# A change to a kernel

A Trainium2 kernel in Tile. Each change is traced through the code before it is run; then its result is given, and at the end why.

## The inputs

From the reference program:

~~~python
D_MODEL = 2048
BATCH = 1
SEQ = 256
DEPTH = 2
N_REC = DEPTH // 2
N_ATTN = DEPTH - N_REC
LRU_WIDTH = D_MODEL
LRU_BLOCKS = 8
LRU_BLOCK_W = LRU_WIDTH // LRU_BLOCKS
CONV_WIDTH = 4
LRU_C = 8.0
HEAD_DIM = 64
N_HEADS = D_MODEL // HEAD_DIM
N_KV_HEADS = N_HEADS // 8
GROUP = N_HEADS // N_KV_HEADS
WINDOW = 128
BLOCK = 128
D_FF = ((8 * D_MODEL // 3 + 255) // 256) * 256
NORM_EPS = 1e-6
NEG_INF = -1e30
kernel_name = "yoco_rglru_swa_sink_hybrid"
_drawn_inputs = setup_inputs
def setup_inputs(seed: int = 0) -> dict:
    key = jax.random.key(seed)
    ks = jax.random.split(key, 24)
    f32 = jnp.float32
    def nrm(k, shape, fan_in):
        return jax.random.normal(k, shape, f32) * (fan_in ** -0.5)
    def gain(k, shape):
        return 1.0 + 0.02 * jax.random.normal(k, shape, f32)
    def bias(k, shape):
        return 0.01 * jax.random.normal(k, shape, f32)
    a8 = jax.random.uniform(ks[13], (N_REC, LRU_WIDTH), f32, 0.9, 0.999)
    s_lam = a8 ** (1.0 / LRU_C)
    lru_lambda = jnp.log(s_lam) - jnp.log1p(-s_lam)
    return {
        "x": jax.random.normal(ks[0], (BATCH, SEQ, D_MODEL), f32),
        "norm1_g": gain(ks[1], (DEPTH, D_MODEL)),
        "norm2_g": gain(ks[2], (DEPTH, D_MODEL)),
        "ffn_w_in": nrm(ks[3], (DEPTH, D_MODEL, 2 * D_FF), D_MODEL),
        "ffn_w_out": nrm(ks[4], (DEPTH, D_FF, D_MODEL), D_FF),
        "lru_w_in": nrm(ks[5], (N_REC, D_MODEL, 2 * LRU_WIDTH), D_MODEL),
        "lru_conv_w": nrm(ks[6], (N_REC, CONV_WIDTH, LRU_WIDTH), CONV_WIDTH),
        "lru_conv_b": bias(ks[7], (N_REC, LRU_WIDTH)),
        "lru_w_rg": nrm(ks[8], (N_REC, LRU_BLOCKS, LRU_BLOCK_W, LRU_BLOCK_W), LRU_BLOCK_W),
        "lru_b_rg": bias(ks[9], (N_REC, LRU_WIDTH)),
        "lru_w_ig": nrm(ks[10], (N_REC, LRU_BLOCKS, LRU_BLOCK_W, LRU_BLOCK_W), LRU_BLOCK_W),
        "lru_b_ig": bias(ks[11], (N_REC, LRU_WIDTH)),
        "lru_lambda": lru_lambda,
        "lru_w_out": nrm(ks[12], (N_REC, LRU_WIDTH, D_MODEL), LRU_WIDTH),
        "kv_norm_g": gain(ks[14], (D_MODEL,)),
        "w_kv": nrm(ks[15], (D_MODEL, 2 * N_KV_HEADS * HEAD_DIM), D_MODEL),
        "k_norm_g": gain(ks[16], (HEAD_DIM,)),
        "w_q": nrm(ks[17], (N_ATTN, D_MODEL, N_HEADS * HEAD_DIM), D_MODEL),
        "q_norm_g": gain(ks[18], (N_ATTN, HEAD_DIM)),
        "sinks": 0.5 * jax.random.normal(ks[19], (N_ATTN, N_HEADS), f32),
        "w_o": nrm(ks[20], (N_ATTN, N_HEADS * HEAD_DIM, D_MODEL), N_HEADS * HEAD_DIM),
    }
def setup_inputs(seed=0):
    import zlib
    import numpy as np
    out = dict(_drawn_inputs(seed))
    spreads = {}
    factors = {'norm1_g': 4.498,
     'norm2_g': 2.81,
     'lru_b_rg': 8.0,
     'lru_b_ig': 8.0,
     'kv_norm_g': 8.0,
     'k_norm_g': 8.0,
     'q_norm_g': 8.0,
     'sinks': 33.924}
    for name, (base, spread) in spreads.items():
        noise = np.random.default_rng([zlib.crc32(name.encode()), seed]).standard_normal(out[name].shape)
        drawn = base * np.exp(spread * noise) if base else spread * noise
        out[name] = __import__('jax').numpy.asarray(drawn.astype(out[name].dtype))
    for name, factor in factors.items():
        out[name] = (out[name] * factor).astype(out[name].dtype)
    return out
~~~

## The kernel

This version passes the check below. Parts that the changes do not touch are left out, as marked.

~~~python
import math
from collections import deque
from contextlib import ExitStack
import numpy as np
import concourse.bacc as bacc
import concourse.bass as bass
import concourse.tile as tile
from concourse import mybir
from concourse.bass_utils import run_bass_kernel_spmd
F32 = mybir.dt.float32
F32R = mybir.dt.float32r
AF = mybir.ActivationFunctionType
ALU = mybir.AluOpType
P = 128
D = 2048
T = 256
DFF = 5632
ND = D // P
NH = DFF // P
HD = 64
EPS = 1e-6
NEG = -1e30
GK = math.sqrt(2.0 / math.pi)
C_N1A, C_N2A, C_N1B, C_N2B, C_KVG = 0, 16, 32, 48, 64
C_CW, C_CB, C_BR, C_BI, C_LAM = 80, 144, 160, 176, 192
C_GK, C_GQ, C_SINK = 208, 209, 210
NPAR = 210 + 64
K_ONE, K_BLK, K_SEL0, K_SEL1, K_ID = 0, 128, 256, 384, 512
K_HS, K_MASK = 640, 642
NCON = 642 + 384
PAD = 152 + 32
class Val:
    def __init__(self, ap=None):
        self.ap = ap
        self.ready = False
class Trunk:
    LD = 4
    LC = 3
    ORDER = "x0 x1 x2 g0 x3 g1 y0 g2 g3 y1 g4 g5 y2 g6 g7 y3"
    NORM0 = 11
    NORM = 6
    MISC = 4
    SPARE = 500.0
    LATER = (740.0, 900.0, 1000.0)
    DEBT = 2500.0
    SYNC = (0, 1, 2)
    PLAIN = 4
    FAST = tuple(range(4, 21, 2))
    PAIRS = (0, 1, 2, 4, 5, 6, 7)
    EVEN = (0, 4)
    OWED = 9000.0
    BUSY = 780.0
    WORK = 37
    NEAR = 7
    MORE = 2800.0
    WARM = 30
    DVE_TICK = 640.0
    ACT_TICK = 800.0
    def __init__(self, ctx, tc, dram):
        self.tc, self.nc, self.d = tc, tc.nc, dram
        nc = self.nc
        const = ctx.enter_context(tc.tile_pool(name="const", bufs=1))
        psum = ctx.enter_context(tc.tile_pool(name="psum", bufs=1, space=bass.MemoryType.PSUM))
        self.par = const.tile([P, NPAR], F32, name="par")
        self.con = const.tile([P, NCON], F32, name="con")
        self.cc = const.tile([P, 32], F32, name="cc")
        self.rstd = [const.tile([P, T + 2], F32, name=f"rstd{i}") for i in range(2)]
        self.nm, self.nt = (const.tile([P, T + 2], F32, name=n) for n in ("nm", "nt"))
        self.r2 = const.tile([P, 2], F32, name="r2")
        self.rrs = [const.tile([P, 48], F32, name=f"rr{i}") for i in range(2)]
        self.zero = const.tile([P, P + T], F32R, name="zero")
        const.tile([P, PAD], F32, name="pad")
        self.raw = [const.tile([P, 1024], F32, name=f"raw{i}") for i in range(4)]
        self.hi = [const.tile([P, 1024], F32R, name=f"hi{i}") for i in range(4)]
        self.lo = [const.tile([P, 1024], F32R, name=f"lo{i}") for i in range(4)]
        self.tmps = deque(const.tile([P, T], F32, name=f"t{i}") for i in range(4))
        self.halves = deque(const.tile([P, T], F32, name=f"h{i}") for i in range(4))
        self.sq = deque(const.tile([P, T], F32, name=f"sq{i}") for i in range(3))
        self.acc = self.sq.popleft()
        self.whole = [deque((i, 0) for i in range(self.NEAR, self.WORK)), deque((i, 0) for i in range(self.NEAR))]
        self.stamp = 0
        self.tick = -2 * self.LD
        self.keep = False
        self.part = {(d, n): deque() for d in (F32, F32R) for n in (False, True)}
        self.spool = const
        for i in range(self.WORK):
            if i == self.NEAR:
                const.tile([P, 16], F32, name="step")
            const.tile([P, 4 * T], F32, tag=f"s{i}", name=f"s{i}")
        self.held = {}
        self.x, self.xt = [None] * 4, [None] * 4
        for i in range(4):
            self.place(i)
        self.dram = ctx.enter_context(tc.tile_pool(name="dram", bufs=1, space=bass.MemoryType.DRAM))
        self.away = {}
        self.sets = [[psum.tile([P, 512], F32, name=f"b{4 * i + j}") for j in range(4)] for i in range(2)]
        self.banks = deque(b for q in self.sets for b in q)
        self.misc = 0
        self.started = False
        self.jobs = []
        self.mixed = {}
        self.pend = deque()
        self.bg = deque()
        self.dve = 0.0
        self.act = 0.0
    def _n(self, ap):
        n = 1
        for s in ap.shape[1:]:
            n *= s
        return n
    def a(self, out, in_, func=AF.Copy, **kw):
        self.act += 100 + 0.833 * self._n(out)
        self.nc.scalar.activation(out, in_, func, **kw)
    def pe(self, ns):
        self.dve -= ns
        self.act -= ns
    def tt(self, out, a, b, op):
        self.dve += 69 + 1.042 * self._n(out)
        self.nc.vector.tensor_tensor(out, a, b, op)
    def stt(self, out, a, s, b, op0, op1):
        self.dve += 69 + 1.042 * self._n(out)
        self.nc.vector.scalar_tensor_tensor(out, a, s, b, op0, op1)
    def ts(self, out, a, s1, s2, op0, op1=None):
        self.dve += 69 + 0.6 * self._n(out)
        if op1 is None:
            self.nc.vector.tensor_scalar(out, a, s1, None, op0)
        else:
            self.nc.vector.tensor_scalar(out, a, s1, s2, op0, op1)
    def rcp(self, out, a):
        self.dve += 69 + 8.4 * self._n(out)
        self.nc.vector.reciprocal(out, a)
    def pool(self, dt, near):
        a, b = self.whole
        if near:
            return b or a
        if dt == F32 and a and b and not self.keep:
            return a if a[0][1] <= b[0][1] else b
        return a or b
    def double(self, dt=F32R, near=False):
        i, _ = self.pool(dt, near).popleft()
        s = self.spool.tile([P, 4 * T], dt, tag=f"s{i}", name=f"s{i}")
        self.held[id(s)] = (i, s)
        return s
    def place(self, i):
        n, _ = self.whole[0].pop() if self.tick < 0 else self.whole[1].popleft()
        s = self.spool.tile([P, 4 * T], F32, tag=f"s{n}", name=f"s{n}")
        self.held[id(s)] = (n, s)
        self.xt[i], self.x[i] = s, s[:, :].rearrange("p (f t) -> p f t", t=T)
    def park(self, i):
        self.away[i] = self.dram.tile([P, 4 * T], F32, name=f"away{self.tick}_{i}")
        self.nc.sync.dma_start(self.away[i][:, :], self.xt[i][:, :])
        self.free(self.xt[i])
    def fetch(self, i):
        self.place(i)
        self.nc.sync.dma_start(self.xt[i][:, :], self.away[i][:, :])
    def back(self, i):
        self.whole[i < self.NEAR].append((i, self.stamp))
    def halved(self, s):
        i, _ = self.held.pop(id(s))
        rec = {"i": i, "tile": s, "free": set()}
        out = []
        for h in range(2):
            v = s[:, 2 * T * h:2 * T * h + 2 * T]
            self.held[id(v)] = (rec, h, v)
            out.append(v)
        return out
    def slot(self, dt=F32R, near=False):
        part = self.part[dt, near]
        q = self.pool(dt, near)
        if part and (not q or part[0][2] <= q[0][1]):
            rec, h, _ = part.popleft()
            rec["free"].discard(h)
            v = rec["tile"][:, 2 * T * h:2 * T * h + 2 * T]
            self.held[id(v)] = (rec, h, v)
            return v
        at = q[0][1]
        a, b = self.halved(self.double(dt, near))
        rec = self.held.pop(id(b))[0]
        rec["near"] = near
        rec["free"].add(1)
        part.appendleft((rec, 1, at))
        return a
    def room_for(self, dt=F32R):
        return len(self.part[dt, False]) + 2 * self.spare()
    def spare(self):
        return sum(map(len, self.whole))
    def free(self, s):
        self.stamp += 1
        rec = self.held.pop(id(s))
        if len(rec) == 2:
            self.back(rec[0])
            return
        rec, h, v = rec
        part = self.part[v.dtype, rec.get("near", False)]
        rec["free"].add(h)
        if len(rec["free"]) == 2:
            mate = next(q for q in part if q[0] is rec)
            part.remove(mate)
            self.back(rec["i"])
        else:
            part.append((rec, h, self.stamp))
    def half(self):
        if self.halves:
            return self.halves.popleft()
        s = self.slot(F32)
        h = s[:, 0:T]
        self.held[id(h)] = (s, h)
        return h
    def free_half(self, h):
        if id(h) in self.held:
            self.free(self.held.pop(id(h))[0])
        else:
            self.halves.append(h)
    def t(self):
        b = self.tmps.popleft()
        self.tmps.append(b)
        return b
    def bank(self):
        return self.banks.popleft()
    def bank4(self):
        for q in self.sets:
            if all(any(b is c for c in self.banks) for b in q):
                for b in q:
                    self.drop(b)
                self.sets.remove(q)
                self.sets.append(q)
                return list(q)
        return [self.bank() for _ in range(4)]
    def drop(self, b):
        self.banks = deque(c for c in self.banks if c is not b)
    def free_bank(self, b):
        self.banks.append(b)
    def room(self):
        return self.misc < self.MISC and self.banks
    def mbank(self):
        self.misc += 1
        return self.banks.popleft()
    def free_mbank(self, b):
        self.misc -= 1
        self.banks.append(b)
    def spawn(self, gen):
        self.bg.append([self.tick, gen])
    def _step(self, task):
        try:
            w = next(task[1])
            if w:
                task[0] = self.tick + w
            return True
        except StopIteration:
            self.bg.remove(task)
            return False
    def run_bg(self):
        self.dve = min(max(self.dve - self.DVE_TICK, -self.SPARE), self.DEBT)
        self.act = min(max(self.act - self.ACT_TICK, -self.SPARE), self.DEBT)
        while self.dve < self.DVE_TICK and self.act < self.ACT_TICK:
            task = next((t for t in self.bg if t[0] <= self.tick), None)
            if task is None:
                break
            self._step(task)
    def half_tick(self):
        self.run_bg()
        self.tick += 1
    def need(self, v):
        while not v.ready:
            for task in list(self.bg):
                self._step(task)
                if v.ready:
                    break
        return v.ap
    def drain(self):
        while self.bg:
            for task in list(self.bg):
                self._step(task)
    def load(self, i):
        dma = self.nc.sync.dma_start
        raw, src = self.raw[i % 4], self.jobs[i][0]
        if i == 0:
            self.nc.scalar.dma_start(self.x[0][:, 0:2, :], self.d["x"][:, 0:2, :])
            self.nc.scalar.dma_start(self.par, self.d["par"])
            for h in range(2):
                dma(raw[:, 512 * h:512 * h + 512], src[:, 512 * h:512 * h + 512])
            dma(self.x[0][:, 2:4, :], self.d["x"][:, 2:4, :])
        else:
            dma(raw, src)
            if i < 4:
                dma(self.x[i], self.d["x"][:, 4 * i:4 * i + 4, :])
        if i == 4:
            dma(self.con, self.d["con"])
    def split(self, i):
        raw, hi, lo = self.raw[i % 4], self.hi[i % 4], self.lo[i % 4]
        if self.jobs[i][2]:
            self.mix(i, raw, hi, lo)
            return
        n = 512 if i == 0 else 1024
        for c in range(0, 1024, n):
            q = slice(c, c + n)
            self.nc.scalar.activation(hi[:, q], raw[:, q], AF.Copy)
            self.nc.vector.tensor_tensor(lo[:, q], raw[:, q], hi[:, q].bitcast(F32), ALU.subtract)
    def mix(self, i, raw, hi, lo):
        act, tt = self.nc.scalar.activation, self.nc.vector.tensor_tensor
        d = self.double(F32, True)
        near = self.jobs[i][2] == 1
        mh, ml = self.double(near=near), self.double(near=near)
        two = lambda ap: ap.rearrange("p (a c) -> p a c", c=T)
        q = slice(T, 4 * T)
        act(hi[:, q], raw[:, q], AF.Copy)
        tt(two(d[:, 0:2 * T]), two(raw[:, T:3 * T]), raw[:, 0:T].unsqueeze(1).to_broadcast([P, 2, T]), ALU.subtract)
        tt(d[:, 2 * T:3 * T], raw[:, 2 * T:3 * T], d[:, 0:T], ALU.add)
        tt(d[:, 3 * T:4 * T], raw[:, 3 * T:4 * T], d[:, 2 * T:3 * T], ALU.subtract)
        act(mh[:, :], d[:, :], AF.Copy)
        tt(lo[:, q], raw[:, q], hi[:, q].bitcast(F32), ALU.subtract)
        self.mark = tt(ml[:, :], d[:, :], mh[:, :].bitcast(F32), ALU.subtract)
        self.free(d)
        self.mixed[i] = (mh, ml)
        self.dve += self.MORE
    def stream(self):
        n = len(self.jobs)
        for i in range(-self.LD, n):
            self.tick = 2 * i
            if i + self.LD < n:
                self.load(i + self.LD)
            if 0 <= i + self.LC < n:
                self.split(i + self.LC)
            if i >= 0:
                self.at = i
                self.jobs[i][1](self.hi[i % 4], self.lo[i % 4])
            else:
                self.half_tick()
            self.run_bg()
        self.drain()
    PARTS = {"h": (1, 0, 2 * T), "a": (1, 0, T), "b": (1, T, 2 * T), "l": (0, 0, T)}
    def products(self, todo, ps, hi, lo, x2, begun, last):
        for n, (k, f, p) in enumerate(todo):
            if 2 * n in (len(todo), len(todo) + 1):
                self.half_tick()
            high, c0, c1 = self.PARTS[p]
            w = (hi if high else lo)[:, k * 512 + f * P:k * 512 + f * P + P]
            self.nc.tensor.matmul(ps[f][:, 0:c1 - c0], w, x2[k][:, c0:c1], start=f not in begun,
                                  stop=last and all(q[1] != f for q in todo[n + 1:]))
            begun.add(f)
    def group(self, src, nk, xs, done, last=False, sync=(), four=False, pre=None):
        st = {}
        both = [(k, f) for k in range(2) for f in range(4)]
        for c in range(nk // 2):
            def mm(hi, lo, c=c):
                if c == 0:
                    st["ps"] = self.bank4() if four else [self.bank() for _ in range(4)]
                    st["begun"] = set()
                if c == pre:
                    self.flush()
                x2 = [self.need(xs[2 * c + kt]) for kt in range(2)]
                if not self.started:
                    self.started = True
                    todo = [(k, f, p) for k in range(2) for q in ("ab", "l") for f in range(4) for p in q]
                elif c == nk // 2 - 1:
                    todo = [(k, f, p) for f in range(4) for k in range(2) for p in "abl"]
                else:
                    run = [(0, 0), (1, 0), (0, 1)] if c in sync else []
                    todo = [(k, f, p) for k, f in both if (k, f) not in run for p in "ab"]
                    at = sync.index(c) if run else 0
                    todo[at:at] = [(k, f, "h") for k, f in run]
                    todo += [(k, f, "l") for k, f in both]
                self.products(todo, st["ps"], hi, lo, x2, st["begun"], c == nk // 2 - 1)
                if last:
                    for q in x2:
                        self.free(q)
                if c == nk // 2 - 1:
                    done([(p, bool(sync) and f < 2) for f, p in enumerate(st["ps"])])
            self.jobs.append((src(c), mm, False))
    def pull(self, bank, o=None, r=None):
        ps, two = bank
        o = self.half() if o is None else o
        if two:
            t = self.t()
            self.a(t, ps[:, T:2 * T])
            self.tt(o, ps[:, 0:T], t, ALU.add)
            if r is not None:
                self.tt(o, o, r, ALU.mult)
        elif r is not None:
            self.tt(o, ps[:, 0:T], r, ALU.mult)
        else:
            self.a(o, ps[:, 0:T])
        self.free_bank(ps)
        return o
    def split_act(self, s, src):
        self.a(s[:, 0:T], src)
        self.tt(s[:, T:2 * T], src, s[:, 0:T].bitcast(F32), ALU.subtract)
    def gained(self, k, gains):
        xt = self.x[k // 4][:, k % 4, :]
        for col, vals in gains:
            g = self.par[:, col + k:col + k + 1]
            s = self.slot()
            self.a(s[:, 0:T], xt, scale=g)
            self.stt(s[:, T:2 * T], xt, g, s[:, 0:T].bitcast(F32), ALU.mult, ALU.subtract)
            vals[k].ap = s
            vals[k].ready = True
    def prep_tile(self, k, gains):
        self.gained(k, gains)
        yield
        yield from self.squares(k)
    def squares(self, k):
        xt = self.x[k // 4][:, k % 4, :]
        sq = self.sq.popleft()
        self.sq.append(sq)
        if k == 0:
            self.a(self.acc, xt, AF.Square)
        else:
            self.a(sq, xt, AF.Square)
            self.tt(self.acc, self.acc, sq, ALU.add)
        yield
    def rsqrt(self, y, m, t, log=False):
        if log:
            self.a(t, m, AF.Ln)
            self.a(y, t, AF.Exp, scale=-0.5)
        else:
            self.a(t, m, AF.Sqrt)
            self.rcp(y, t)
        self.tt(t, y, y, ALU.mult)
        self.tt(t, t, m, ALU.mult)
        self.ts(t, t, -0.5, 1.5, ALU.mult, ALU.add)
        self.tt(y, y, t, ALU.mult)
    def norm(self, r, wait=NORM):
        nc = self.nc
        yield wait
        while not self.room():
            yield 1
        ps = self.mbank()
        one = self.con[:, K_ONE:K_ONE + P]
        nc.tensor.matmul(ps[:, 0:T], one, self.acc, start=True, stop=True)
        for b in range(2):
            nc.tensor.matmul(ps[:, T + b:T + b + 1], self.acc[:, b * P:(b + 1) * P],
                             self.con[:, K_ONE:K_ONE + 1], start=True, stop=True)
        yield 1
        y = self.rstd[r]
        m, t = self.nm, self.nt
        self.ts(m, ps[:, 0:T + 2], 1.0 / D, EPS, ALU.mult, ALU.add)
        self.free_mbank(ps)
        self.rsqrt(y, m, t)
        self.rv[r].ready = True
    def residual(self, g, ps, gains, r, out=None):
        for f in range(4):
            xt = self.x[g][:, f, :]
            p, two = ps[f]
            self.tt(xt, xt, p[:, 0:T], ALU.add)
            if two:
                t = self.t()
                self.a(t, p[:, T:2 * T])
                self.tt(xt, xt, t, ALU.add)
            self.free_bank(p)
            if out is not None:
                self.nc.sync.dma_start(out[:, 4 * g + f, :], xt)
        if out is not None:
            return
        def task():
            for f in range(4):
                yield from self.prep_tile(4 * g + f, gains)
            if g == 3:
                yield from self.norm(r)
        self.spawn(task())
    def project(self, w, nk, xs, gains, r, out=None):
        for g in range(4):
            def done(ps, g=g):
                self.residual(g, ps, gains, r, out)
            self.group(lambda c, g=g: w[g, c], nk, xs, done, g == 3, () if out is not None and g == 3 else self.SYNC)
    def fast_group(self, src, xn, mx, g, done, final):
        nc = self.nc
        st = {"begun": set()}
        def put(h, x, w, n=1):
            b = h // 2
            nc.tensor.matmul(st["ps"][b][:, h % 2 * T:(h % 2 + n) * T], x, w, start=b not in st["begun"], stop=True,
                             skip_group_check=True)
            st["begun"].add(b)
        def plain(c, hi, lo):
            x2 = [self.need(xn[2 * c + kt]) for kt in range(2)]
            wide = []
            for kt in range(2):
                for i in range(2):
                    xh, xl = (x2[kt][:, q * T + i * P:q * T + i * P + P] for q in range(2))
                    for x, w in ((xh, hi), (xl, hi), (xh, lo)):
                        wide.append((2 - 2 * i, x, w[:, kt * 2 * T:kt * 2 * T + 2 * T]))
            todo = [(h + e, x, w[:, e * T:e * T + T]) for h, x, w in wide for e in range(2)]
            for k, t in enumerate(todo):
                if k == len(todo) // 2:
                    self.half_tick()
                put(*t)
        def fast(c, hi, lo):
# ... lines 487 to 508 left out
            def mm(hi, lo, c=c):
                if c == 0:
                    st["ps"] = self.bank4()
                if c == self.EVEN[1]:
                    self.flush()
                (fast if c in self.PAIRS else plain)(c, hi, lo)
                if c == 7:
                    done(st["ps"])
            self.jobs.append((src(c), mm, (c in self.PAIRS) + (c in self.EVEN)))
    def flush(self):
        while self.pend:
            self.pend.popleft()()
    def ffn(self, l, xs, r, gains, rn, col, out=None):
# ... lines 522 to 528 left out
        def normed():
            while not self.rv[r].ready:
                yield 1
            rs = self.rstd[r][:, 0:T]
            for p in range(8):
                while self.spare() < 4:
                    yield 1
                n, d = self.slot(F32), self.double()
# ... lines 537 to 566 left out
        def split():
            for p in range(NH // 2):
                while not raws[p].ready:
                    yield 1
                while self.spare() < 2:
                    yield 1
                s, d = raws[p].ap, self.double()
                v = d[:, :].rearrange("p (a b c) -> p a b c", a=2, b=2)
                self.a(v[:, :, 0, :], two(s))
                with self.tc.issue_after(self.mark.ins):
                    self.tt(v[:, :, 1, :], two(s), v[:, :, 0, :].bitcast(F32), ALU.subtract)
                self.free(s)
                for j, q in enumerate(self.halved(d)):
                    hid[2 * p + j].ap = q
                    hid[2 * p + j].ready = True
                yield
        def raw(g, s):
            raws[g].ap = s
            raws[g].ready = True
        for g in range(NH // 2):
            def start(ps, g=g):
# ... lines 588 to 590 left out
                def task():
                    while not self.rv[r].ready:
                        yield 1
                    while not self.room_for(F32):
                        yield 1
                    s = self.slot(F32)
# ... lines 597 to 645 left out
                def turn():
                    p = self.mbank()
                    for j in range(2):
                        for i in range(2):
                            nc.tensor.transpose(p[:, j * T + i * P:j * T + i * P + P],
                                                h[:, (1 - i) * T + j * P:(1 - i) * T + j * P + P],
                                                self.con[:, K_ID:K_ID + P])
                    s = self.slot(F32)
                    self.a(s, p)
                    self.free_mbank(p)
                    self.free(h)
                    raw(g, s)
# ... lines 658 to 667 left out
                def begin():
                    self.spawn(normed())
                    self.DEBT = self.OWED
                    self.usual, self.DVE_TICK = self.DVE_TICK, self.BUSY
                    self.keep = True
# ... lines 673 to 675 left out
        def end():
            self.DEBT = Trunk.DEBT
            self.DVE_TICK = self.usual
            self.keep = False
# ... lines 680 to 682 left out
    def with_(self, job, first):
        src, mm, fast = job
        def both(hi, lo):
            first()
            mm(hi, lo)
        return src, both, fast
# ... lines 689 to 708 left out
    def scaled(self, o, bank):
        if self.rv[0].ready:
            self.pull(bank, o, self.rstd[0][:, 0:T])
        else:
            self.late.append(o)
            self.pull(bank, o)
    def rescale(self):
        while not self.rv[0].ready:
            yield 1
        for o in self.late:
            self.tt(o, o, self.rstd[0][:, 0:T], ALU.mult)
            yield
        self.late = []
    def lru(self, gains, rn):
# ... lines 723 to 793 left out
        def recur(v):
            A = lambda s: s[:, 0:T]
            B = lambda s: s[:, T:2 * T]
# ... lines 797 to 823 left out
        def y_group(g):
            def done(ps):
# ... lines 826 to 830 left out
                def task():
# ... lines 832 to 843 left out
                    for f in range(4):
                        s, o = th[f]
                        k = 4 * g + f
                        self.stt(o, o, 1.0, v[f], ALU.add, ALU.mult)
                        while not hs[k].ready:
                            yield 1
                        h = hs[k].ap[:, 0:T]
# ... lines 851 to 867 left out
    def kv(self, xs, r, gains):
# ... lines 869 to 874 left out
        def done(ps):
# ... lines 876 to 879 left out
            def task():
                while not self.rv[r].ready:
                    yield 1
                rs = self.rstd[r][:, 0:T]
# ... lines 884 to 894 left out
                for j in range(2):
                    while not self.room():
                        yield 1
                    p2.append(self.mbank())
# ... lines 899 to 902 left out
                for j in range(2):
                    A, B = (sl[j][:, h * T:(h + 1) * T] for h in range(2))
# ... lines 905 to 912 left out
                for h in range(4):
                    while not self.room():
                        yield 1
                    p = self.mbank()
# ... lines 917 to 945 left out
                    def more():
                        for k in range(ND):
                            self.gained(k, gains)
                            yield
# ... lines 950 to 966 left out
                        nc.tensor.matmul(o, xh, wh, start=k == 0, stop=False)
                        nc.tensor.matmul(o, xh, wl, start=False, stop=False)
                        nc.tensor.matmul(o, xl, wh, start=False, stop=k == ND - 1)
                for q in x2:
                    self.free(q)
                if c == 7:
                    done(ps)
            self.jobs.append((w[c], mm, False))
    def attn(self, xs, r, gains, rn):
        nc, con, par = self.nc, self.con, self.par
        w = self.d["w_q"]
        at = [Val() for _ in range(ND)]
        r2 = self.r2
        self.pairs = 0
        one = con[:, K_ID:K_ID + P]
        blocks = ((0, 0, P), (1, P, 3 * P))
        def head_pair(k, qt, rr):
            yield 1
            while not (self.kd[k // 4].ready and self.v[0].ready and self.v[1].ready):
                yield 1
            kd, f = self.kd[k // 4].ap, k % 4
            sm = self.half()
            mx, nm, es, den = (sm[:, 4 * i:4 * i + 4] for i in range(4))
            ps, sc = [], []
            for hh in range(2):
                while not self.room():
                    yield 1
                ps.append(self.mbank())
            for hh in range(2):
                for b, c0, c1 in blocks:
                    w = qt[:, hh * T + b * P:hh * T + b * P + P]
                    for j in range(2):
                        nc.tensor.matmul(ps[hh][:, c0:c1], w, kd[j][:, 0:c1 - c0], start=j == 0, stop=j == 1)
            self.pe(520)
            yield 1
            for hh in range(2):
                while not self.room_for(F32):
                    yield 1
                s = self.slot(F32)
                sc.append(s)
                for b, c0, c1 in blocks:
                    i = b * 2 + hh
                    self.dve += 69 + 1.042 * (c1 - c0)
                    nc.vector.tensor_tensor_reduce(
                        s[:, c0:c1], ps[hh][:, c0:c1], con[:, K_MASK + c0:K_MASK + c1],
                        rr[:, b * 8 + f * 2 + hh:b * 8 + f * 2 + hh + 1],
                        par[:, C_SINK + 4 * k + hh:C_SINK + 4 * k + hh + 1], ALU.add, ALU.max,
                        accum_out=mx[:, i:i + 1])
                yield
            for p in ps:
                self.free_mbank(p)
            self.free(qt)
            self.ts(nm, mx, -1.0, None, ALU.mult)
            self.tt(es, par[:, C_SINK + 4 * k:C_SINK + 4 * k + 4], mx, ALU.subtract)
            self.a(es, es, AF.Exp)
            for hh in range(2):
                for b, c0, c1 in blocks:
                    i = b * 2 + hh
                    o = sc[hh][:, c0:c1]
                    self.a(o, o, AF.Exp, bias=nm[:, i:i + 1], accum_out=den[:, i:i + 1])
                yield
            self.tt(den, den, es, ALU.add)
            self.rcp(den, den)
            for hh in range(2):
                for b, c0, c1 in blocks:
                    i = b * 2 + hh
                    o = sc[hh][:, c0:c1]
                    self.ts(o, o, den[:, i:i + 1], None, ALU.mult)
                yield
            self.free_half(sm)
            yield 2
            ps, pT = [], []
            for hh in range(2):
                while not self.room():
                    yield 1
                p = self.mbank()
                for j in range(3):
                    nc.tensor.transpose(p[:, j * P:(j + 1) * P], sc[hh][:, j * P:(j + 1) * P], one)
                ps.append(p)
                self.pe(400)
            yield 1
            for hh in range(2):
                s = self.slot(F32)
                pT.append(s)
                self.a(s[:, 0:384], ps[hh][:, 0:384])
                self.free_mbank(ps[hh])
                self.free(sc[hh])
                yield
            yield 2
            while not self.room():
                yield 1
            p = self.mbank()
            c = (k // 4) * HD
            v0, v1 = (q.ap[:, c:c + HD] for q in self.v)
            for c0, c1, o0, vb in ((0, P, 0, v0), (P, T, P, v0), (T, 3 * P, P, v1)):
                for hh in range(2):
                    nc.tensor.matmul(p[HD * hh:HD * hh + HD, o0:o0 + P], vb, pT[hh][:, c0:c1],
                                     start=c0 < T, stop=c0 != P)
            for t in pT:
                self.free(t)
            self.pe(650)
            yield 1
            s = self.slot()
            self.split_act(s, p[:, 0:T])
            self.free_mbank(p)
            at[k].ap = s
            at[k].ready = True
            self.pairs += 1
            if self.pairs == ND:
                for q in self.kvs:
                    self.free(q)
            yield
        def finish(g, ps):
            cut = lambda ap, c: ap.rearrange("p (h c) -> p h c", c=c)
            qs = {}
            for u in range(2):
                for b in range(2):
                    while self.room_for() < 2:
                        yield 1
                    s = self.slot()
                    qs[u, b] = s
                    v, o = cut(s[:, :], P), cut(ps[b][:, u * T:u * T + T], HD)
                    self.a(v[:, :, 0:HD], o)
                    self.tt(v[:, :, HD:P], o, v[:, :, 0:HD].bitcast(F32), ALU.subtract)
                    yield
            rr, m, t = (self.rrs[g % 2][:, 16 * i:16 * i + 16] for i in range(3))
            for b in range(2):
                s = self.slot(F32)
                self.a(s[:, :], ps[b][:, :], AF.Square)
                self.dve += 69 + 1.042 * 512
                nc.vector.tensor_reduce(m[:, 8 * b:8 * b + 8], cut(s[:, :], HD), mybir.AxisListType.X, ALU.add)
                self.free(s)
                self.free_bank(ps[b])
                yield
            while not self.rv[r].ready:
                yield 1
            rt = self.rstd[r][:, T:T + 2]
            if g == 0:
                self.stt(r2, rt, 1.0 / HD, rt, ALU.mult, ALU.mult)
            for b in range(2):
                self.ts(m[:, 8 * b:8 * b + 8], m[:, 8 * b:8 * b + 8], r2[:, b:b + 1], EPS, ALU.mult, ALU.add)
            self.rsqrt(rr, m, t, True)
            for b in range(2):
                self.ts(rr[:, 8 * b:8 * b + 8], rr[:, 8 * b:8 * b + 8], rt[:, b:b + 1],
                        1.0 / math.sqrt(HD), ALU.mult, ALU.mult)
            yield 1
            for f in range(4):
                while not self.room():
                    yield 1
                p = self.mbank()
                for hh in range(2):
                    for b in range(2):
                        i, c = f % 2 * 2 + hh, hh * T + b * P
                        nc.tensor.transpose(p[:, c:c + P], qs[f // 2, b][:, i * P:i * P + P].bitcast(F32), one)
                self.pe(440)
                yield 1
                while not self.room_for():
                    yield 1
                qt = self.slot()
                self.a(qt[:, :], p[:, :])
                self.free_mbank(p)
                if f % 2:
                    for b in range(2):
                        self.free(qs[f // 2, b])
                self.spawn(head_pair(4 * g + f, qt, rr))
                yield 2
        def queries(g, c):
            st = self.qst
            def mm(hi, lo):
                if c == 0:
                    st[g] = [self.bank() for _ in range(2)]
                x2 = [self.need(xs[2 * c + kt]) for kt in range(2)]
                for kt in range(2):
                    wh, wl = (q[:, kt * 512:kt * 512 + 512] for q in (hi, lo))
                    for b in range(2):
                        xh, xl = (x2[kt][:, i * T + b * P:i * T + b * P + P] for i in range(2))
                        for x, q in ((xh, wh), (xl, wh), (xh, wl)):
                            nc.tensor.matmul(st[g][b][:, :], x, q, start=c + kt == 0 and x is xh and q is wh,
                                             stop=c == 7 and kt == 1 and q is wl)
                    if kt == 0:
                        self.half_tick()
                if g == 3:
                    for q in x2:
                        self.free(q)
                if c == 7:
                    self.spawn(finish(g, st[g]))
            self.jobs.append((w[g, c], mm, False))
        self.qst = {}
        for g in range(4):
            for c in range(8):
                queries(g, c)
        self.project(self.d["w_o"], ND, at, gains, rn)
    def run(self):
        nc, d = self.nc, self.d
        self.rv = {i: Val() for i in range(4)}
        self.rstd = {0: self.rstd[0], 1: self.rstd[1], 2: self.rstd[0], 3: self.rstd[1]}
        vals = lambda: [Val() for _ in range(ND)]
        self.xs0, x1, xk, x2, x3 = (vals() for _ in range(5))
        def first():
            for k in range(ND):
                self.gained(k, [(C_N1A, self.xs0)])
                yield 2 * (k == 1)
            for k in range(ND):
                yield from self.squares(k)
            yield from self.norm(0, self.NORM0)
            self.decay()
        self.spawn(first())
        nc.vector.memset(self.zero[:, :].bitcast(F32), 0.0)
        p = self.bank()
        for _ in range(self.WARM):
            nc.tensor.matmul(p[:, 0:T], self.zero[:, 0:P], self.zero[:, P:P + T], start=True, stop=True)
        self.free_bank(p)
        self.lru([(C_N2A, x1)], 1)
        self.ffn(0, x1, 1, [(C_KVG, xk)], 2, C_N2A)
        self.kv(xk, 2, [(C_N1B, x2)])
        self.attn(x2, 2, [(C_N2B, x3)], 3)
        self.ffn(1, x3, 3, None, None, C_N2B, d["out"])
        self.stream()
def tiles(w):
    k, f = w.shape
    w = np.asarray(w).reshape(k // 256, 2, P, f // 512, 512)
    return np.ascontiguousarray(w.transpose(3, 0, 2, 1, 4)).reshape(f // 512, k // 256, P, 1024)
def feat(v):
    return v.reshape(-1, P).T
def constants():
    i = np.arange(P)
    con = np.zeros((P, NCON), np.float32)
    con[:, K_ONE:K_ONE + P] = 1.0
    con[:, K_BLK:K_BLK + P] = (i[:, None] // HD) == (i[None, :] // HD)
    con[:, K_SEL0:K_SEL0 + P] = i[:, None] == (i[None, :] % HD)
    con[:, K_SEL1:K_SEL1 + P] = i[:, None] == (HD + i[None, :] % HD)
    con[:, K_ID:K_ID + P] = np.eye(P)
    con[:, K_HS:K_HS + 2] = (i[:, None] // HD) == np.arange(2)[None, :]
    own = np.where(i[None, :] <= i[:, None], 0.0, NEG)
    prev = np.where(i[None, :] > i[:, None], 0.0, NEG)
    con[:, K_MASK:K_MASK + 384] = np.concatenate([own, prev, own], axis=1)
    return con
def kernel(x, norm1_g, norm2_g, ffn_w_in, ffn_w_out, lru_w_in, lru_conv_w, lru_conv_b,
           lru_w_rg, lru_b_rg, lru_w_ig, lru_b_ig, lru_lambda, lru_w_out,
           kv_norm_g, w_kv, k_norm_g, w_q, q_norm_g, sinks, w_o):
    arr = {}
    arr["x"] = np.ascontiguousarray(np.asarray(x)[0].T.reshape(ND, P, T).transpose(1, 0, 2))
    par = [feat(norm1_g[0]), feat(norm2_g[0]), feat(norm1_g[1]), feat(norm2_g[1]), feat(kv_norm_g)]
    par += [feat(lru_conv_w[0][j]) for j in range(4)]
    par += [feat(lru_conv_b[0]), feat(lru_b_rg[0]), feat(lru_b_ig[0]), feat(lru_lambda[0])]
    par += [np.tile(k_norm_g, 2)[:, None], np.tile(q_norm_g[0], 2)[:, None]]
    sk = np.asarray(sinks)[0].reshape(16, 1, 2)
    par += [np.tile(np.tile(sk, (1, 2, 1)).reshape(1, 64), (P, 1))]
    arr["par"] = np.ascontiguousarray(np.concatenate([np.asarray(p) for p in par], axis=1))
    arr["con"] = constants()
    arr["lru_in"] = tiles(lru_w_in[0])
    g = np.stack([np.asarray(lru_w_rg)[0], np.asarray(lru_w_ig)[0]], axis=1)
    arr["gate"] = np.ascontiguousarray(g.reshape(8, 2, 2, P, 256).transpose(0, 3, 1, 2, 4)).reshape(8, P, 1024)
    arr["lru_out"] = tiles(lru_w_out[0])
    arr["kv"] = tiles(w_kv)[0]
    arr["w_q"] = tiles(w_q[0])
    arr["w_o"] = tiles(w_o[0])
    for l in range(2):
        wi = np.asarray(ffn_w_in)[l].reshape(D, 2, NH // 2, 2 * P)[:, ::-1].transpose(0, 2, 1, 3).reshape(D, 2 * DFF)
        arr[f"ffn_in{l}"] = tiles(wi)
        arr[f"ffn_out{l}"] = tiles(ffn_w_out[l])
    nc = bacc.Bacc("TRN2", target_bir_lowering=False, num_devices=1, dynamic_dma_scratch_size=2048)
    dram = {n: nc.dram_tensor(f"in_{n}", v.shape, F32, kind="ExternalInput").ap() for n, v in arr.items()}
    dram["out"] = nc.dram_tensor("out_y", (P, ND, T), F32, kind="ExternalOutput").ap()
    with tile.TileContext(nc) as tc:
        with ExitStack() as ctx:
            trunk = Trunk(ctx, tc, dram)
            trunk.run()
    r = run_bass_kernel_spmd(nc, [{f"in_{n}": v for n, v in arr.items()}], core_ids=[0])
    y = r.results[0]["out_y"]
    return np.ascontiguousarray(y.transpose(1, 0, 2).reshape(1, D, T).transpose(0, 2, 1))
~~~

## The check

Each version is built for the chip and then run in the instruction-level simulator with its race detector on. The run must end, and the outputs must be finite and agree with the reference within bounds. A version can fail by a data race, a semaphore race, a deadlock, NaN or inf, wrong values, a read of memory that it has not written, or a refusal by the build. The simulator fills memory that was never written with NaN and refuses most reads of bytes that still belong to an earlier tile. Tile gives a tile its slot at its first write; tiles of one tag take their slots in the order in which the code first writes them, while other ready work may be reordered; a deadlock over slots is found when the kernel is built. The race detector takes semaphore waits and drains, with what follows from them, as order. Queue order serves between TensorE's matmuls and transposes, except in the row-tile case below; on another engine it does not order a compute instruction's write after an earlier compute instruction's read, whatever the distance. It also counts as data races, when nothing orders them, two engines on one PSUM bank and 32-partition quadrant, reads included; two matmuls from different row tiles of one tiling mode into one bank and quadrant; and two Pool instructions in which different Q7 cores both read or both write the same 16 partitions, the cores being counted from each operand's start partition. A wait on an engine's compute instruction covers its earlier compute instructions. Most reads of SBUF or PSUM bytes last written under another tensor's name are refused, padding included.

## Change 1, to the kernel above

~~~diff
--- before.py
+++ after.py
@@ -38,6 +38,7 @@
     LC = 3
     ORDER = "x0 x1 x2 g0 x3 g1 y0 g2 g3 y1 g4 g5 y2 g6 g7 y3"
     NORM0 = 11
+    XLOAD = {2: 1, 5: 2, 7: 3}
     NORM = 6
     MISC = 4
     SPARE = 500.0
@@ -93,6 +94,7 @@
             self.place(i)
         self.dram = ctx.enter_context(tc.tile_pool(name="dram", bufs=1, space=bass.MemoryType.DRAM))
         self.away = {}
+        self.got = 0
         self.sets = [[psum.tile([P, 512], F32, name=f"b{4 * i + j}") for j in range(4)] for i in range(2)]
         self.banks = deque(b for q in self.sets for b in q)
         self.misc = 0
@@ -282,8 +284,10 @@
             dma(self.x[0][:, 2:4, :], self.d["x"][:, 2:4, :])
         else:
             dma(raw, src)
-            if i < 4:
-                dma(self.x[i], self.d["x"][:, 4 * i:4 * i + 4, :])
+            if i in self.XLOAD:
+                n = self.XLOAD[i]
+                dma(self.x[n], self.d["x"][:, 4 * n:4 * n + 4, :])
+                self.got = n
         if i == 4:
             dma(self.con, self.d["con"])
     def split(self, i):
@@ -1164,6 +1168,8 @@
         self.xs0, x1, xk, x2, x3 = (vals() for _ in range(5))
         def first():
             for k in range(ND):
+                while self.got < k // 4:
+                    yield 1
                 self.gained(k, [(C_N1A, self.xs0)])
                 yield 2 * (k == 1)
             for k in range(ND):
~~~

### Trace

1. The diff, hunk by hunk.
- Class `Trunk` gains `XLOAD = {2: 1, 5: 2, 7: 3}`, a Python table from job number to x group.
- `__init__` gains the Python counter `self.got = 0`.
- `load` issues the DMAs into `self.x[1]`, `self.x[2]` and `self.x[3]` (each [128, 4, 256] fp32) at loads 2, 5 and 7 instead of 1, 2 and 3, and sets `self.got = n`.
- `first()` yields while `self.got < k // 4`, before `gained(k)` traces reads of `self.x[k // 4]`.
- No tag, shape, bank or explicit semaphore changes.

2. When is each group loaded? `stream` calls `self.load(i + self.LD)` with LD = 4.
- Load 0 runs at i = -4 (tick -8) and writes x[0] in two parts, `0:2` on the scalar queue and `2:4` on sync.
- Load 2 runs at i = -2 (tick -4): x[1].
- Load 5 runs at i = 1 (tick 2): x[2].
- Load 7 runs at i = 3 (tick 6): x[3].

Each group is still written once and whole, since `4 * n:4 * n + 4` gives 4:8, 8:12 and 12:16.

3. Can a read of x be traced before its write? For k = 0..3, `k // 4` is 0 and `got` is 0, so there is no wait, and x[0] was loaded at tick -8. The task is stepped only from `run_bg` or `need`, both after `load` within an iteration. For k = 4 the guard holds until tick -4. For k = 8 it holds until tick 2, and for k = 12 until tick 6. `self.got = n` follows its `dma(...)`, so the write precedes the read in program order. Tile then derives the semaphore wait. Without the guard, budget stepping would have reached k = 8 near tick -3, far ahead of the DMA at tick 2; the `while` line closes that.

4. `squares(k)` has no guard of its own. It starts only after the first `for k in range(ND)` loop ends, which needs `got >= 3`. All four groups are written by then.

5. Can `need` spin for ever? It loops `while not v.ready` over the background tasks without calling `load`, so a value demanded before its load would never become ready. `group` demands xs[2c] and xs[2c+1] in its own job c. ORDER begins with x0. `x_group` and the lines that interleave the first jobs of x0 and x1 are left out, so the use of `group` with these values is not seen in the print. With that:
- job 0 needs 0, 1 (group 0);
- job 1 needs 0, 1 (group 0);
- job 2 needs 2, 3 (group 0);
- job 3 needs 2, 3 (group 0);
- job 4 needs 4, 5, with got = 1 since i = -2;
- job 5 needs 4, 5, covered as well;
- job 6 needs 6, 7, covered;
- job 7 needs 8, 9, with got = 2 since i = 1, and job 9 needs 12, 13, with got = 3 since i = 3.

Every demand comes three iterations after its load, except job 2, which comes four after. The `yield 1` delay in the guard does not block `need`, because `_step` ignores the due tick.

6. Could the x slots be used by another tile meanwhile? `place(i)` at tick -8 takes `self.whole[0].pop()`: 36, 35, 34, 33. These leave the free deque and sit in `held`. No later `double` can pick those tags, so a later first write of x[2] meets no tile of the same tag in between. No DMA destination overlaps another live tile.

7. The rstd for norm 0 comes later. Gains finish after tick 6 and 16 squares cost about 336 ns of DVE each against 640 per tick, so they end around tick 15 to 18. With NORM0 = 11, `rv[0].ready` falls near tick 30 rather than near 20. The done of x0 is at tick 21 and x1's at 31. Does a bank pulled too early lose its scale? `scaled` puts it in `self.late` while `rv[0]` is not ready, and `rescale` multiplies every entry once it is ready. No append can follow readiness, so `self.late = []` drops nothing. x0 already took this path by the earlier estimate. x1 may now join it. How readers order themselves behind `rescale` is in left-out lines.

8. `norm` reads `self.con`, loaded at i = 0, well before tick 29. Its bank wait is guarded by `room()`. The scratch `self.acc` is next needed by `residual` of lru's projection, many groups later. Gate jobs begin no earlier than job 24 (tick 48), after readiness.

9. Slot pressure: xs0 still takes 16 half slots, 8 doubles out of 33, only later. The deques choose different indices, but `held` and `back` keep ownership exact. DMA volume and operands are unchanged and legal.

10. Weighing: no fault appears in the printed lines. The riskiest new access is `gained(8)` reading x[2], written only at tick 2; `while self.got < k // 4` closes it, and job 7 demanding it at i = 7 keeps `need` finite. The residual risk is the later rstd in the hidden lru tasks. The forecast is a pass.

Verdict before the run: it passes the check (chance of passing: 90 in 100).

### Result

The version passed the check. It also gave the right result on a Trainium2 chip.

## Why change 1 passed

A near version read memory that it had not written, or went out of bounds:

~~~text
RuntimeError: Attempt to read data for sbuf tensor s35_135 (id: 41) accessed memory that's uninitialized
~~~

From that version to this one:

~~~diff
--- before.py
+++ after.py
@@ -95,4 +95,5 @@
         self.dram = ctx.enter_context(tc.tile_pool(name="dram", bufs=1, space=bass.MemoryType.DRAM))
         self.away = {}
+        self.got = 0
         self.sets = [[psum.tile([P, 512], F32, name=f"b{4 * i + j}") for j in range(4)] for i in range(2)]
         self.banks = deque(b for q in self.sets for b in q)
@@ -287,4 +288,5 @@
                 n = self.XLOAD[i]
                 dma(self.x[n], self.d["x"][:, 4 * n:4 * n + 4, :])
+                self.got = n
         if i == 4:
             dma(self.con, self.d["con"])
@@ -1167,4 +1169,6 @@
         def first():
             for k in range(ND):
+                while self.got < k // 4:
+                    yield 1
                 self.gained(k, [(C_N1A, self.xs0)])
                 yield 2 * (k == 1)
~~~

`gained(k)` makes Tile record a read of `self.x[k // 4]`, so the load must already stand earlier in the program. `XLOAD` moves the load of x[1] from load 1 (tick -6) to load 2 (tick -4), while `first()` is paced only by its engine budget and one `yield 2`.

By hand, at tick -8 it does k = 0 and 1, then yields 2. At tick -6 the DVE budget restarts at -500, each `gained` adds about 336, and k = 2, 3, 4 and 5 all start below 640 (k = 5 at about 507). Unguarded, k = 4 therefore reads x[1] one load before its DMA exists in the program; no semaphore can repair that.

The near version's message fits: `place` pops 36, 35, 34, 33, so tag s35 is x[1], and `s35_135` is likely that tile. The lines that differ are `self.got = n`, set after the DMA, and `while self.got < k // 4`, which holds k = 4 until load 2, k = 8 until load 5 and k = 12 until load 7.

`need` cannot spin: job 4 wants group 1 at i = 4, job 7 group 2 at i = 7, job 9 group 3 at i = 9, after loads at i = -2, 1 and 3. The deciding rule, that memory must be written before it is read, comes from the check and the message; the read's place comes from the code.

The trace in hindsight. The forecast was right. Step 3 decided it, by the correct guard.

Step 3 is a tick late in "would have reached k = 8 near tick -3": k = 8 falls at tick -4 by the budget, and the first bad read is already k = 4 at tick -6, as tag s35 bears out. Its "stepped only from `run_bg` or `need`" is also false, since `drain` steps tasks too, though only after every load.

Step 5 is false in "Every demand comes three iterations after its load, except job 2": job 0 comes four after; job 1 five; jobs 2, 4 and 7 six; jobs 3 and 5 seven; job 6 eight.

Step 7 is false in "16 squares cost about 336 ns of DVE each": `squares(0)` issues only the ScalarE `Square`, so 15 of them do.

Step 5 rested on the left-out `x_group`, and step 7 on left-out readers behind `rescale` and on estimated ticks. The pass settles both doubts for this version.

To carry over. When a load is moved later in a kernel whose background tasks are traced by an engine budget, run the budget by hand to the first read of each moved buffer and check that a guard, set after the DMA is issued, holds that read back. Then check that any demand loop which issues no loads comes after them.
